# A change to a kernel

A Trainium2 kernel in raw Bass. Each change is traced through the code before it is run; then its result is given, and at the end why.

## The inputs

From the reference program:

~~~python
D_MODEL = 1024
BATCH = 1
SEQ = 1024
DEPTH = 1
D_MIX = 2 * D_MODEL
D_POOL = D_MIX // 2
D_MLSTM = D_MIX - D_POOL
POOL_WINDOWS = (2, 4, 8, 16)
N_POOL_GROUPS = len(POOL_WINDOWS)
POOL_GROUP_DIM = D_POOL // N_POOL_GROUPS
N_HEADS = 4
HEAD_DIM = D_MLSTM // N_HEADS
QKV_BLOCK = 4
N_QKV_BLOCKS = D_MLSTM // QKV_BLOCK
CONV_WIDTH = 5
CHUNK = 128
N_DIRS = 2
EPS = 1e-6
NEG_INF = -1e30
D_MIX_2 = D_MODEL
HEAD_DIM_2 = 64
W_A = D_MIX_2 // 4
W_B = D_MIX_2 // 4
W_C = D_MIX_2 - W_A - W_B
N_HEADS_A = W_A // HEAD_DIM_2
N_Q_HEADS = W_C // HEAD_DIM_2
GQA_GROUP = 4
N_KV_HEADS = N_Q_HEADS // GQA_GROUP
KV_W = N_KV_HEADS * HEAD_DIM_2
CONV_WIDTH_2 = 31
CONV_PAD = CONV_WIDTH_2 // 2
WINDOW = 128
BLOCK = 128
N_BUCKETS = 32
MAX_DISTANCE = 128
LN_EPS = 1e-5
NEG_INF_2 = -1e30
DEEPNORM_ALPHA = (2 * DEPTH) ** 0.25
DEEPNORM_BETA = (8 * DEPTH) ** -0.25
SPLITS = (W_A, W_A, W_A,
          W_B, W_B, W_B,
          W_C, KV_W, KV_W, W_C)
_drawn_inputs = setup_inputs
def setup_inputs(seed=0):
    out = dict(first_inputs(seed))
    for name, value in second_inputs(seed + 1).items():
        if name != "x":
            out[name + "_2"] = value
    return out
def setup_inputs(seed=0):
    import zlib
    import numpy as np
    out = dict(_drawn_inputs(seed))
    spreads = {}
    factors = {'conv_b': 3.953,
     'ln_in_b_2': 2.77,
     'gmlp_ln_g_2': 8.0,
     'gmlp_ln_b_2': 53.043,
     'b_spatial_2': 6.273,
     'conv_b_2': 8.0,
     'conv_ln_g_2': 8.0,
     'conv_ln_b_2': 39.963,
     'attn_sink_2': 64.0,
     'rel_bias_2': 5.475,
     'post_ln_b_2': 2.737}
    for name, (base, spread) in spreads.items():
        noise = np.random.default_rng([zlib.crc32(name.encode()), seed]).standard_normal(out[name].shape)
        drawn = base * np.exp(spread * noise) if base else spread * noise
        out[name] = __import__('jax').numpy.asarray(drawn.astype(out[name].dtype))
    for name, factor in factors.items():
        out[name] = (out[name] * factor).astype(out[name].dtype)
    return out
~~~

## The kernel

This version passes the check below. Parts that the changes do not touch are left out, as marked.

~~~python
from contextlib import ExitStack
import numpy as np
import concourse.bass as bass
from concourse import mybir
F32 = mybir.dt.float32
F32R = mybir.dt.float32r
ALU = mybir.AluOpType
ACT = mybir.ActivationFunctionType
AX_X = mybir.AxisListType.X
P = 128
S = 1024
D = 1024
NT = S // P
KT = D // P
HALF = 512
CW = 256
# ... lines 17 to 22 left out
NH = 4
HD = 256
TAPS = 5
NU = NH * NT * 2
ROWS = 2 * NH * NT
AUG = HD + 1
TAPS2 = 31
PAD2 = TAPS2 // 2
# ... lines 31 to 34 left out
BAND = 3 * P
# ... lines 36 to 69 left out
def chunk_plan():
    plan = []
    for g in range(4):
        plan += [("w_in", g, "f"), ("w_in", 4 + g, "f")]
# ... lines 74 to 80 stand in the diff
    plan += [("w_out_2", c, "o") for c in range(4)]
    return plan
def build(nc, I, out):
    plan = chunk_plan()
    size = {"f": 4, "t": 8, "o": 8}
    first = [0]
    for _, _, layout in plan:
        first.append(first[-1] + size[layout])
    NCH = len(plan)
# ... lines 90 to 105 stand in the diff
        "w_in_2": I["w_in_2"][0], "w_out_2": I["w_out_2"][0],
    }
    x_v = I["x"][0].rearrange("(t p) d -> p t d", p=P)
    out_v = out[0].rearrange("(t p) d -> p t d", p=P)
    hpool_d = nc.dram_tensor("hpool", [P, NT, D], F32).ap()
    smz_d = nc.dram_tensor("smz", [P, KT, S], F32).ap()
# ... lines 112 to 117 left out
    with ctx:
# ... lines 119 to 133 left out
        (u_hi, u_lo, qT0, qT1, kt0, kt1, v0, v1, ST0, ST1, Wb, yt1, tmpj, smzb, h2, Q, y2a, _q, y2b, glu, _h, agb) = region(
            2 * SL,
            [("u_hi", [P, KT, S], F32R), ("u_lo", [P, KT, S], F32R)],
            [("qT0", [P, 2, S], F32), ("qT1", [P, 2, S], F32),
             ("kt0", [P, NT, HD], F32), ("kt1", [P, NT, HD], F32),
             ("v0", [P, NT, AUG], F32), ("v1", [P, NT, AUG], F32),
# ... lines 140 to 146 left out
        xr, yp_hi, um, ym_hi, x2_hi, res = region(
            SL, [("xr", [P, NT, D], F32)], [("yp_hi", [P, KT, S], F32R)], [("um", [P, KT, S], F32)],
            [("ym_hi", [P, KT, S], F32R)], [("x2_hi", [P, KT, S], F32R)], [("res", [P, NT, D], F32)])
        yp_lo, cc, ym_lo, x2_lo, y2c = region(
# ... lines 151 to 157 left out
        def y2(j, part):
            if j < 4:
                return y2a[:, (j + 2) % 4, part, :]
            return (y2b, y2c)[j // 2 - 2][:, j % 2, part, :]
        (_k, vrow, vrow2, junk, relst, hot,
         px, pta, ptb, sz, yr, pw,
         hst,
# ... lines 165 to 171 stand in the diff
            8976,
            [("_k", [P, 4 * XPAD], F32), ("vrow", [V_CW2, P], F32), ("vrow2", [V_N - V_CW2, P], F32), ("junk", [P, D], F32),
             ("relst", [8, RELS], F32), ("hot", [33, RELS], F32)],
            [("px", [P, 2, XPAD], F32), ("pta", [P, XPAD], F32), ("ptb", [P, XPAD], F32),
             ("sz", [P, 2, S], F32), ("yr", [P, 2, HALF], F32), ("pw", [P, 2, 2, CW], F32)],
            [("hst", [P, NT, HALF], F32)],
            [("cva", [P, 2, S], F32), ("mzs", [P, 2, HALF], F32), ("bd", [P, KT, P], F32),
             ("bt", [P, 3, KT, P], F32), ("wg", [P, 24, 2, 8], F32), ("ga", [P, 16, 32], F32)],
            [("hc0", [P, NT, HD], F32), ("Pm", [P, 2, P], F32), ("kwb", [P, 2, HD], F32), ("bdh", [P, 2, P], F32),
             ("Amat", [P, KT, P], F32), ("hc1", [P, NT, HD], F32), ("Cst", [P, 2, 2, AUG], F32),
             ("tmpi", [P, 2, AUG], F32), ("yt0", [P, HALF], F32),
             ("gs", [P, 2, 2, NH, NT], F32), ("nM", [ROWS, P], F32), ("cols", [P, 5, ROWS], F32)],
# ... lines 184 to 190 stand in the diff
            [("_a", [P, 5 * S], F32), ("wsr", [P, 4, P], F32), ("wsT", [P, 4, P], F32), ("sg", [P, 2, HALF], F32),
             ("bb", [P, 2, P], F32), ("bsb", [P, 2, P], F32)],
            [("pog", [P, D], F32), ("pob", [P, D], F32)],
# ... lines 194 to 203 left out
        VT = sb("VT", [P, V_N])
# ... lines 205 to 210 left out
        rs = sb("rs", [P, NT])
# ... lines 212 to 217 left out
        v2_ = sb("v2_", [P, NT])
# ... lines 219 to 221 left out
        rcx = sb("rcx", [P, 2, 2])
        bank = [ctx.enter_context(nc.psum_tensor(f"bank{i}", [P, 512], F32)) for i in range(4)]
        wide = [ctx.enter_context(nc.psum_tensor(f"wide{m}", [P, S], F32)) for m in range(2)]
# ... lines 225 to 231 stand in the diff
            "t_intra t_h t_x2 t_sp t_cv t_vt t_sc t_pt t_pv "
            "v_chain v_vec v_var v_xn v_ulo v_px v_yr v_ylo v_hp v_glu v_conv v_gs v_r v_rif v_cols v_hw v_C "
            "v_tot v_h v_hn v_y1 v_h2 v_lnv v_nmr v_xh v_x2lo v_bnv v_ln2 v_ug v_sp v_yab v_cv2 v_s v_rc "
            "v_o v_cg v_pT v_y2lo v_r2 v_gain v_out "
# ... lines 236 to 242 stand in the diff
        block = ctx.enter_context(nc.Block())
        def unit(n):
            h, p, d = n // 16, n % 16 // 2, n % 2
# ... lines 246 to 248 left out
            return h * 14 + p * 2 + d
        FILL = {m: (m,) for m in range(12)}
        TURN = {7: 0, 9: 1, 11: 2, 13: 3}
# ... lines 252 to 264 stand in the diff
            return g, n, p, lo, min(NT, n + 2) - lo
        def piece(i):
            g, hf, p = i // 4, i % 4 // 2, i % 2
# ... lines 268 to 271 left out
        def y_tile(n):
# ... lines 273 to 275 left out
            g, hf, p, _ = piece(n - 8)
            return gated[g][:, p, hf * HALF:(hf + 1) * HALF], 4 + 2 * g + p, hf
        @block.sync
        def _(sp_):
            def wt(w):
                name, c, layout = plan[w]
                if w >= 1:
                    sp_.wait_ge(s["w_lo"], w)
                if layout == "o":
                    k = c // 2 * HALF
                    sp_.dma_start(wraw[:, :, :].rearrange("p (k b) n -> p k (b n)", b=2), sources[name][k:k + HALF, :].rearrange("(k p) n -> p k n", p=P)
                                  [:, :, c % 2 * HALF:(c % 2 + 1) * HALF]).then_inc(s["l_wraw"], 16)
                    return
                sp_.dma_start(wraw[:, :, :], sources[name].rearrange("(k p) n -> p k n", p=P)
                              [:, :, c * CW:(c + 1) * CW]).then_inc(s["l_wraw"], 16)
# ... lines 291 to 363 left out
            for n in range(16):
# ... lines 365 to 370 left out
                if n == 9:
                    sp_.wait_ge(s["v_r"], 1)
                    for d in range(2):
                        for a in range(2):
                            sp_.dma_start(rms8[32 * d:32 * d + 4, a, :],
                                          rp[32 * d:32 * d + 32, a:a + 1]
                                          ).then_inc(s["l_am"], 16)
                if n == 11:
                    sp_.wait_ge(s["v_r"], 2)
                    for d in range(2):
                        sp_.dma_start(rpc[32 * d:32 * d + 32, 0:1],
                                      rms8[32 * d:32 * d + 4, 3, :]).then_inc(s["l_am"], 16)
                if n == 13:
                    sp_.wait_ge(s["v_r"], 3)
# ... lines 385 to 421 stand in the diff
            sp_.dma_start(wsr[:, :, :], I["w_spatial_2"][0].rearrange("h i j -> i h j")).then_inc(s["l_rows2"], 16)
            for h in range(4):
                sp_.dma_start(bsb[64 * (h % 2):64 * (h % 2) + 64, h // 2, :],
                              I["b_spatial_2"][0, h].partition_broadcast(64)).then_inc(s["l_rows2"], 16)
            wt(W_KV)
            wt(W_Q0)
            sp_.wait_ge(s["a_k"], 2)
            sp_.dma_start(kB[64:128, :], kA[0:64, :]).then_inc(s["l_kB"], 16)
            sp_.dma_start(kB[0:64, :], kA[64:128, :]).then_inc(s["l_kB"], 16)
# ... lines 431 to 448 left out
            sp_.wait_ge(s["t_gemm"], first[W_O2])
# ... lines 450 to 455 left out
            sp_.dma_start(pog[:, :], I["post_ln_g_2"].partition_broadcast(P)).then_inc(s["l_po"], 16)
# ... lines 457 to 469 left out
        def _(g_):
            def split(w):
                g_.wait_ge(s["l_wraw"], 16 * (w + 1))
                if w != W_2:
                    if w >= 2:
                        g_.wait_ge(s["t_gemm"], done(w - 2))
                    g_.tensor_copy(whi[w % 2][:, :, :], wraw[:, :, :]).then_inc(s["w_hi"], 1)
                g_.wait_ge(s["w_hi"], w + 1)
                g_.tensor_tensor(wlo[w % 2][:, :, :], wraw[:, :, :], whi[w % 2][:, :, :].bitcast(F32),
                                 ALU.subtract).then_inc(s["w_lo"], 1)
# ... lines 480 to 508 left out
            def weighted_keys(n):
                _, p, d, ck, r = unit(n)
# ... lines 511 to 519 left out
                g_.tensor_tensor(brd(q), brd(q), msk[:, :, :], ALU.add).then_inc(s["g_br"], 1)
# ... lines 521 to 524 left out
                g_.tensor_tensor(y, y, smzb[:, :], ALU.mult).then_inc(s["g_ymul"], 1)
# ... lines 526 to 532 left out
            def units(h):
                g_.wait_ge(s["a_hq"], 12 * h + 8)
                g_.wait_ge(s["v_cols"], 1)
                for n in range(16 * h, 16 * h + 16):
                    _, _, _, ck, _ = unit(n)
# ... lines 538 to 540 left out
                    if n >= 2:
                        g_.wait_ge(s["t_intra"], n - 1)
                    g_.tensor_tensor(Pm[:, n % 2, :], STs[h % 2][:, ck, :], Wb[:, n % 2, :], ALU.mult
                                     ).then_inc(s["g_P"], 1)
# ... lines 545 to 563 left out
            for n in range(4 * NH - 5, 4 * NH):
                gate_low(n)
            split(W_OM + 2)
            def gain(t, half):
                g_.wait_ge(s["l_ln"], 48)
# ... lines 569 to 588 stand in the diff
            g_.memset(glu[:, :, PAD2 + S:GPAD], 0.0).then_inc(s["g_init"], 1)
            g_.wait_ge(s["l_gb"], 32)
            g_.tensor_scalar(nsink[:, :], sink[:, :], -1.0, 1.0, ALU.mult, ALU.mult).then_inc(s["g_sk"], 1)
            for w in range(W_AV, W_CG1 + 1):
                split(w)
            parts = [0]
            def split_part(w, part):
                if part == 0:
                    g_.wait_ge(s["l_wraw"], 16 * (w + 1))
                    g_.wait_ge(s["t_gemm"], done(w - 2))
                ks = slice(2 * part, 2 * part + 2)
                g_.tensor_copy(whi[w % 2][:, ks, :], wraw[:, ks, :]).then_inc(s["g_part"], 1)
                parts[0] += 1
                g_.wait_ge(s["g_part"], parts[0])
                ins = g_.tensor_tensor(wlo[w % 2][:, ks, :], wraw[:, ks, :], whi[w % 2][:, ks, :].bitcast(F32),
                                       ALU.subtract)
                if part == 3:
                    ins.then_inc(s["w_lo"], 1)
            def sinks(x):
                g, _, p, _, _ = pair(x)
                g_.tensor_copy(sp[:, x % 2, :, BAND], nsink[:, 4 * g + 2 * p:4 * g + 2 * p + 2]
                               ).then_inc(s["g_sk"], 1)
            def scale_p(x):
                g, _, _, _, nb = pair(x)
                g_.wait_ge(s["v_rc"], x + 1)
                for i in range(2):
                    row = sp[:, x % 2, i, BAND - nb * P:BAND]
                    g_.tensor_scalar(row, row, rcx[:, x % 2, i:i + 1], 0.5 if g else 1.0, ALU.mult, ALU.mult
                                     ).then_inc(s["g_nm"], 1)
            g_.wait_ge(s["g_sk"], 1)
# ... lines 619 to 633 left out
            g_.wait_ge(s["l_po"], 32)
            for t in range(LATE_2):
                g_.wait_ge(s["a_out"], t + 1)
                g_.tensor_tensor(res[:, t, :], res[:, t, :], pob[:, :], ALU.add).then_inc(s["g_out"], 1)
        bank_of = {}
        @block.tensor
        def _(pe):
# ... lines 641 to 648 left out
            def ring_g(name, value):
                b = ring[0] % ring_n[0]
                ring[0] += 1
                return take(b, name, value)
            def ring_x(name, value):
                b = 4 + ring[1] % 4
                ring[1] += 1
                return take(b, name, value)
            def three(ps, pairs_hi_lo, k, nk):
                (ah, al), (bh, bl) = pairs_hi_lo
# ... lines 659 to 665 stand in the diff
                if layout == "o":
                    nk = 4
                    wh = wh[:, :, :].rearrange("p (k b) n -> p k (b n)", b=2)
                    wl = wl[:, :, :].rearrange("p (k b) n -> p k (b n)", b=2)
                pe.wait_ge(s["w_lo"], w + 1)
                if ps is None:
                    ps = ring_g(name, value)
                for k in ks:
                    if k >= nk:
                        break
                    if layout == "f":
                        mt, nh = feature_tile(w, i)
                        c, t = slice(mt * P, (mt + 1) * P), slice(nh * HALF, (nh + 1) * HALF)
# ... lines 679 to 685 stand in the diff
                                   ((hi[:, k, t], lo[:, k, t]), (wh[:, k, c], wl[:, k, c])), k, KT)
                    if k == nk - 1:
                        mm.then_inc(s["t_gemm"], 1)
                    if between:
                        between(k)
                return ps
# ... lines 692 to 835 left out
            def turn_h(h, i):
                n = 4 * h + i
                mt, nh = head_quarter(n)[0] % 2, head_quarter(n)[1]
                pe.wait_ge(s["v_hn"], NT * h + 4 * nh + 4)
                if h < NH - 1:
                    ps = fill("a_t1", n + 1)
                else:
                    ps = ring_x("v_y1", 12 + 2 * i + 1)
                for b in range(4):
                    mm = pe.transpose(ps[:, b * P:(b + 1) * P], hcs[h % 2][:, 4 * nh + b, mt * P:(mt + 1) * P],
                                      idn)
                mm.then_inc(s["t_h"], 1)
            def units(h):
# ... lines 849 to 851 left out
                for n in range(16 * h, 16 * h + 16):
                    _, p, d, ck, r = unit(n)
                    if p:
# ... lines 855 to 860 left out
                        mm.then_inc(s["t_inter"], 1)
# ... lines 862 to 866 left out
                    pe.wait_ge(s["g_P"], n + 1)
                    ps = take(4 + n % 4, "v_h", n + 1)
                    pe.matmul(ps[:, 0:AUG], Pm[:, n % 2, :], v[:, ck, :], start=True, stop=True
                              ).then_inc(s["t_intra"], 1)
                    if p < NT - 1:
                        m = upd_of(h, p, d)
                        pe.wait_ge(s["g_kw"], m + 1)
# ... lines 874 to 888 left out
                pe.transpose(ps[:, n * ROWS:(n + 1) * ROWS], r4[:, n, :], cst[0:ROWS, C_ID:C_ID + ROWS])
            pe.matmul(ps[:, 4 * ROWS:5 * ROWS], ones[0:ROWS, :], rn[:, :], start=True, stop=True
                      ).then_inc(s["t_rows"], 1)
# ... lines 892 to 934 stand in the diff
            for i in range(NT):
                group(W_AV, i, x2_hi, x2_lo, "a_av", i + 1)
            pe.wait_ge(s["l_rows2"], 80)
# ... lines 938 to 984 left out
            def pair_scores(x):
                g, n, p, lo, nb = pair(x)
# ... lines 987 to 994 left out
            def turn_p(x):
                _, _, _, _, nb = pair(x)
# ... lines 997 to 1003 left out
            def weigh(x):
                g, _, _, lo, nb = pair(x)
# ... lines 1006 to 1012 left out
            def side(n, ks=range(KT)):
                b = 2 + n % 2
                if n < 4:
                    w, i, name, value, hi, lo = W_CG1, n, "v_cg", n + 1, x2_hi, x2_lo
                elif n < 8:
                    w, i, name, value, hi, lo = W_Q1, n - 4, "a_q", n + 1, x2_hi, x2_lo
                else:
                    w, i, name, value, hi, lo = W_O2 + (n - 8) // NT, n % NT, "v_r2", n - 7, y2_hi, y2_lo
# ... lines 1021 to 1067 left out
        def filled(eng, t_name, t_value, name, value):
            eng.wait_ge(s[t_name], t_value)
            return bank[bank_of[name, value]]
        @block.vector
        def _(ve):
            count = [0]
            def mark(ins):
                count[0] += 1
                ins.then_inc(s["v_chain"], 1)
# ... lines 1077 to 1119 left out
            for g in range(4):
# ... lines 1121 to 1123 left out
                for m in range(2):
                    src, width = px[:, m, :], XPAD
                    for step in range(g + 1):
                        dst = (pta, ptb)[step % 2]
# ... lines 1128 to 1168 left out
            for j in range(KT):
# ... lines 1170 to 1176 left out
                for q in (0, 1, 3, 4):
                    sh = q - mid
                    a0, a1 = max(0, -sh), S - max(0, sh)
                    ins = ve.scalar_tensor_tensor(acc[:, a0:a1], um[:, j, a0 + sh:a1 + sh], tap(q), acc[:, a0:a1],
# ... lines 1181 to 1253 left out
            def mix_y(h, i):
                n = 4 * h + i
                j = V_MH + head_quarter(n)[0]
                if h == NH - 1:
                    ps = filled(ve, "t_h", n + 1, "v_y1", 12 + 2 * i + 1)
                    ve.wait_ge(s["a_t1"], n + 1)
# ... lines 1260 to 1266 stand in the diff
                ve.wait_ge(s["a_t1"], n + 1)
                y = yts[n % 2][:, :]
                ve.scalar_tensor_tensor(y, cc[:, jt, nh * HALF:(nh + 1) * HALF], VT[:, V_SK + jt:V_SK + jt + 1], y,
                                        ALU.mult, ALU.add).then_inc(s["v_y1"], 1)
            def state(h, n):
                _, p, d, ck, r = unit(n)
# ... lines 1273 to 1275 left out
                if p:
                    ve.wait_ge(s["t_inter"], upd_of(h, p - 1, d) + 1)
                    ve.wait_ge(s["v_C"], 2 * m - 2)
                elif h:
                    ve.wait_ge(s["t_inter"], 14 * h)
                for k in range(2):
                    pu = filled(ve, "t_upd", m + 1, "v_C", 2 * m + k + 1)
                    if p:
                        ins = ve.scalar_tensor_tensor(Cst[:, d, k, :], Cst[:, d, k, :], cols[:, 4, r:r + 1],
                                                      pu[:, 0:AUG], ALU.mult, ALU.add)
                    else:
                        ins = ve.tensor_copy(Cst[:, d, k, :], pu[:, 0:AUG])
                    ins.then_inc(s["v_C"], 1)
            def head_stats(h):
# ... lines 1290 to 1294 left out
                ve.tensor_scalar(v1_[:, :], mv[:, :, 1], EPS, None, ALU.add).then_inc(s["v_lnv"], 1)
            def total(h, n):
                _, p, d, _, _ = unit(n)
# ... lines 1298 to 1302 left out
            def output(h, n):
                _, p, d, at, _ = unit(n)
                ps = filled(ve, "t_intra", n + 1, "v_h", n + 1)
                acc, scale = hcs[h % 2][:, at, :], den[:, 1, d:d + 1]
                if p < NT // 2:
                    if n % 16 == 0 and h >= 2:
                        ve.wait_ge(s["t_h"], 4 * (h - 1))
                    ins = ve.tensor_scalar(acc, ps[:, 0:HD], scale, None, ALU.mult)
                else:
                    ve.wait_ge(s["v_h"], n - 2)
                    ins = ve.scalar_tensor_tensor(acc, ps[:, 0:HD], scale, acc, ALU.mult, ALU.add)
                ins.then_inc(s["v_h"], 1)
            def units(h):
                for q in range(8 * h, 8 * h + 8):
                    n = 2 * q
                    _, p, _, _, r0 = unit(n)
# ... lines 1319 to 1354 left out
            ve.wait_ge(s["v_cols"], 1)
            for h in range(NH):
                units(h)
# ... lines 1358 to 1368 stand in the diff
                ve.tensor_scalar(v1_[:, t:t + 1], mv[:, t, 1:2], eps, None, ALU.add).then_inc(s["v_lnv"], 1)
                mark(ve.scalar_tensor_tensor(h2[:, t, :], h2[:, t, :], mv[:, t, 0:1], gain[:, :],
# ... lines 1371 to 1382 stand in the diff
                chain(ve.tensor_scalar(v2_[:, t:t + 1], v2_[:, t:t + 1], LN_EPS / D, EPS * LN_EPS, ALU.mult, ALU.add))
                if t < NT - 1:
# ... lines 1385 to 1391 stand in the diff
                ps = filled(ve, "t_x2", n + 1, "v_x2lo", n + 1)
# ... lines 1393 to 1419 stand in the diff
            ve.wait_ge(s["g_init"], 7)
            def conv2(q0, q1):
                for q in range(q0, q1):
                    for m in range(2):
                        src, acc = glu[:, m, q:q + S], wide[m][:, :]
                        w = VT[:, V_CW2 + 2 * q + m:V_CW2 + 2 * q + m + 1]
                        if q == 0:
                            ins = ve.tensor_scalar(acc, src, w, VT[:, V_CB2 + m:V_CB2 + m + 1], ALU.mult, ALU.add)
                        else:
                            ve.wait_ge(s["v_cv2"], 2 * q + m - 1)
                            dst = cacc[:, m, :] if q == TAPS2 - 1 else acc
                            ins = ve.scalar_tensor_tensor(dst, src, w, acc, ALU.mult, ALU.add)
                        ins.then_inc(s["v_cv2"], 1)
            def row_roots(value):
# ... lines 1434 to 1436 left out
                ve.tensor_scalar(v1_[:, :], mv[:, :, 1], LN_EPS, None, ALU.add).then_inc(s["v_lnv"], 1)
                ve.wait_ge(s["a_sd"], value)
# ... lines 1439 to 1494 left out
            def pair_scores(x):
                g, n, p, _, nb = pair(x)
# ... lines 1497 to 1510 left out
            def gate_out(x):
                g, n, p, _, _ = pair(x)
# ... lines 1513 to 1564 left out
            def final_norm(t):
# ... lines 1566 to 1574 left out
                ins = ve.reciprocal(rs[:, t:t + 1], sd[:, t:t + 1])
# ... lines 1576 to 1593 left out
        def _(ac):
# ... lines 1595 to 1730 left out
            def weight(n):
                _, _, d, _, r = unit(n)
# ... lines 1733 to 1764 left out
            def units(h):
                weight(16 * h)
                for n in range(16 * h, 16 * h + 16):
                    _, p, d, _, r = unit(n)
# ... lines 1769 to 1801 left out
            ac.activation(r4[:, 0, :], nM[:, :], ACT.Exp, bias=rpc[:, 0:1]).then_inc(s["a_r"], 1)
            ac.activation(r4[:, 1, :], rb[:, :], ACT.Exp).then_inc(s["a_r"], 1)
            ac.activation(r4[:, 2, :], r4[:, 3, :], ACT.Exp, bias=rpc[:, 1:2]).then_inc(s["a_r"], 1)
            ac.activation(rpc[:, 2:3], rpc[:, 0:1], ACT.Exp, bias=rpc[:, 1:2]).then_inc(s["a_r"], 1)
# ... lines 1806 to 1810 left out
            for h in range(NH):
                units(h)
            ac.wait_ge(s["v_lnv"], NH)
            root(sd[:, :], v1_[:, :])
# ... lines 1815 to 1821 stand in the diff
                              accum_out=(ss, ssb)[half][:, t:t + 1]).then_inc(s["a_ss2"], 1)
            def root_h(t):
                ac.wait_ge(s["v_lnv"], NH + t + 1)
                root(sd[:, t:t + 1], v1_[:, t:t + 1])
            def high_x2(*ns):
                for n in ns:
                    hf, j = n // 8, n % 8
# ... lines 1829 to 1868 stand in the diff
            for n in range(4):
                ps = filled(ac, "t_gemm", first[W_KV] + n + 1, "a_k" if n < 2 else "a_vt", n % 2 + 1)
                sl = slice((n % 2) * HALF, (n % 2 + 1) * HALF)
                if n < 2:
                    ac.activation(kA[:, sl], ps[:, :], ACT.Copy).then_inc(s["a_k"], 1)
                else:
                    ac.activation(qT2[:, 0, sl], ps[:, :], ACT.Copy).then_inc(s["a_vt"], 1)
                if n == 1:
                    ac.wait_ge(s["v_lnv"], NH + NT + 1)
                    root(sd[:, :], v1_[:, :])
            ps = filled(ac, "t_vt", 1, "a_wsT", 1)
            ac.wait_ge(s["v_glu"], 4)
            ac.activation(wsT[:, :, :], ps[:, :].rearrange("p (h i) -> p h i", h=4), ACT.Copy).then_inc(s["a_wsT"], 1)
# ... lines 1882 to 1890 left out
            def features(w, i, dst, base, f):
                m, nh = feature_tile(w, i)
                ps = filled(ac, "t_gemm", first[w] + i + 1, "a_f", base + i + 1)
                ac.activation(dst[:, m, nh * HALF:(nh + 1) * HALF], ps[:, :], f).then_inc(s["a_f"], 1)
            def high_y2(n):
# ... lines 1896 to 1900 left out
                ac.activation(y2(j, 0)[:, hf * HALF:(hf + 1) * HALF], src, ACT.Copy).then_inc(s["a_y2hi"], 1)
# ... lines 1902 to 1928 left out
            def weights(x):
                nb = pair(x)[4]
                ac.wait_ge(s["g_sk"], x + 2)
                for i in range(2):
                    ac.wait_ge(s["v_s"], 2 * x + i + 1)
                    row = sp[:, x % 2, i, BAND - nb * P:BAND + 1]
# ... lines 1935 to 1991 left out
~~~

## The check

Each version is built for the chip and then run in the instruction-level simulator with its race detector on. The run must end, and the outputs must be finite and agree with the reference within bounds. A version can fail by a data race, a semaphore race, a deadlock, NaN or inf, wrong values, a read of memory that it has not written, or a refusal by the build. The simulator fills memory that was never written with NaN and refuses most reads of bytes that still belong to an earlier tile.

## Change 1, to the kernel above

~~~diff
--- before.py
+++ after.py
@@ -74,7 +74,7 @@
     plan += [("w_out_pool", c, "o") for c in (0, 2, 1, 3)]
     plan += [("w_in", 8 + h, "f") for h in range(4)]
     plan += [("w_in", 12 + h, "f") for h in range(4)]
-    plan += [("w_out_m", c, "t") for c in range(4)]
+    plan += [("w_out_m", c, "o") for c in (0, 2, 1, 3)]
     plan += [("w_in_2", 3, "f"), ("w_in_2", 4, "f"), ("w_in_2", 1, "t"), ("w_in_2", 8, "f"),
              ("w_in_2", 6, "f"), ("w_in_2", 0, "f"), ("w_in_2", 2, "f"), ("w_in_2", 9, "f"),
              ("w_in_2", 5, "f"), ("w_in_2", 10, "f"), ("w_in_2", 7, "f")]
@@ -90,16 +90,29 @@
     W_POOL, W_OP, W_MX, W_MZ, W_OM, W_2 = 0, 8, 12, 16, 20, 24
     (W_BA, W_BB, W_AV, W_KV, W_Q0, W_AU, W_AG, W_CG0, W_BG, W_CG1, W_Q1) = range(W_2, W_2 + 11)
     W_O2 = W_2 + 11
-    PAIR = [(2, t) for t in range(5)] + [(3, t) for t in range(4)]
-    PAIR += [(2, 5), (3, 4), (2, 6), (3, 5), (2, 7), (3, 6), (3, 7)]
-    NORM_AT = {22: (0,), 23: (1,), 24: (2,), 25: (3,), 27: (4,), 29: (5,), 31: (6, 7)}
-    LATE, LATE_2 = 3, 6
+    ORDER = (0, 1, 4, 5, 2, 3, 6, 7)
+    PAIR = [(2, 0), (2, 1), (2, 2), (3, 0), (2, 3), (3, 1), (2, 4), (3, 2),
+            (2, 5), (3, 3), (2, 6), (3, 4), (2, 7), (3, 5), (3, 6), (3, 7)]
+    LATE_2 = 6
     def out_order():
-        return [(c, t) for c in range(2) for t in range(NT)] + PAIR
+        return [(0, t) for t in ORDER] + [(1, t) for t in range(NT)] + PAIR
+    def done_out(c, t):
+        return first[W_OM] + 1 + out_order().index((c, t))
+    def summed(c, t):
+        if c == 0:
+            return 1 + ORDER.index(t)
+        return (9 if c == 1 else 17) + t
+    X2_GROUPS = [(0, 0), (0, 1), (1, 0), (1, 1), (0, 2), (0, 3), (1, 2), (1, 3)]
+    def x2_count(w, i):
+        if w - W_2 < 2:
+            return X2_GROUPS.index((w - W_2, i)) + 1
+        return first[w] - first[W_2] + i + 1
     TAIL = [(c, t) for c in range(2) for t in range(4)] + [(c, t) for t in range(4, NT) for c in range(2)]
     def done(w):
         if w - W_OM in (2, 3):
-            return first[W_OM] + 1 + max(i for i, (c, _) in enumerate(out_order()) if c == w - W_OM)
+            return done_out(w - W_OM, NT - 1)
+        if w == W_BA:
+            return first[W_2] + x2_count(W_BA, 3)
         return first[w + 1]
     sources = {
         "w_in": I["w_in"][0], "w_out_pool": I["w_out"][0][0:D, :], "w_out_m": I["w_out"][0][D:2 * D, :],
@@ -165,7 +178,7 @@
          cva, mzs, bd, bt, wg, ga,
          hc0, Pm, kwb, bdh, Amat, hc1, Cst, tmpi, yt0, gs, nM, cols,
          rif, rl, rb, r4, rz, rp, rpc, rms8, rn,
-         hm, gob, lgb, lbb, sqj,
+         _y, gob, lgb, lbb, sqj,
          kA, kB, vt, qT2, rbias, sp, pT,
          _a, wsr, wsT, sg, bb, bsb,
          pog, pob) = region(
@@ -184,7 +197,7 @@
             [("rif", [ROWS, 2, P], F32), ("rl", [ROWS, P], F32), ("rb", [ROWS, P], F32),
              ("r4", [ROWS, 4, P], F32), ("rz", [ROWS, P], F32), ("rp", [ROWS, 2], F32),
              ("rpc", [ROWS, 4], F32), ("rms8", [36, 4, NT], F32), ("rn", [ROWS, ROWS], F32)],
-            [("hm", [P, 2, NT, CW], F32), ("gob", [P, D], F32), ("lgb", [P, D], F32), ("lbb", [P, D], F32),
+            [("_y", [P, 4, HALF], F32), ("gob", [P, D], F32), ("lgb", [P, D], F32), ("lbb", [P, D], F32),
              ("sqj", [P, HALF], F32)],
             [("kA", [P, S], F32), ("kB", [P, S], F32), ("vt", [P, NT, P], F32), ("qT2", [P, 2, S], F32),
              ("rbias", [P, 4, BAND], F32), ("sp", [P, 2, 2, SPW], F32), ("pT", [P, 2, BAND], F32)],
@@ -225,7 +238,7 @@
         bank += [wide[i // 2][:, i % 2 * 512:(i % 2 + 1) * 512] for i in range(4)]
         names = (
             "l_wraw l_cst l_mask l_hot l_rows l_wn l_gb l_wg l_pw0 l_pw1 l_xh0 l_xh1 l_h0 l_h1 l_h2 l_h3 "
-            "l_smz l_br0 l_br1 l_br2 l_br3 l_am l_ln l_rows2 l_rb0 l_rb1 l_kB l_po "
+            "l_smz l_sml l_br0 l_br1 l_br2 l_br3 l_am l_ln l_rows2 l_rb0 l_rb1 l_kB l_po "
             "o_rel o_band o_h0 o_h1 o_mz0 o_mz1 o_sp0 o_sp1 o_out "
             "w_hi w_lo "
             "t_vec t_x t_gemm t_mix t_bt t_gate t_rows t_hw t_st t_upd t_inter "
@@ -236,7 +249,7 @@
             "a_rel a_ss a_sd a_uhi a_px a_sz a_yhi a_um a_c a_mz a_bt a_r a_hq a_st a_W a_tmp a_t1 "
             "a_ymhi a_ss2 a_x2hi a_q a_av a_wsT a_glu a_k a_f a_cs "
             "a_p a_pT a_cg a_y2hi a_vt a_out "
-            "g_init g_bd g_bdh g_br g_P g_kw g_ymul g_ymlo g_gob g_xh g_out g_part g_nm g_sk"
+            "g_init g_bd g_bdh g_br g_P g_kw g_ymul g_ymlo g_gob g_out g_part g_nm g_sk"
         ).split()
         s = {n: sem(n) for n in names}
         l_x = [sem(f"l_x{i}") for i in range(NT)]
@@ -252,13 +265,13 @@
         GATE_MUL = {16 * h + m + 2: 4 * (h - 1) + i for h in range(1, NH) for m, i in TURN.items()}
         GATE_LOW = {16 * h + m + 3: 4 * (h - 1) + i for h in range(1, NH) for m, i in TURN.items()}
         def feature_tile(w, i):
-            return (i % 2, i // 2) if w in (W_POOL, W_BA, W_Q1) else (i // 2, i % 2)
+            return (i % 2, i // 2) if w in (W_POOL, W_BA, W_BB, W_Q1) else (i // 2, i % 2)
         def head_quarter(n):
             return (2 * (n // 4) + n % 2, n % 4 // 2) if n >= 12 else (n // 2, n % 2)
         def yt_last(i):
             return hc0[:, 2 * i:2 * i + 2, :].rearrange("p a b -> p (a b)")
         def smz_last(i):
-            return qT0[:, i // 2, (i % 2) * HALF:(i % 2 + 1) * HALF]
+            return v0[:, :, :].rearrange("p a b -> p (a b)")[:, i * HALF:(i + 1) * HALF]
         def pair(x):
             g, n, p = x // 16, x % 16 // 2, x % 2
             lo = max(0, n - 1)
@@ -385,37 +398,43 @@
                     sp_.dma_start(nm_t.ap(), nM[:, :]).then_inc(s["o_rel"], 16)
             sp_.wait_ge(s["o_mz0"], 128)
             sp_.wait_ge(s["o_mz1"], 128)
-            for n in range(16):
+            def gate_rows(n):
+                dst = smzb[:, :] if n < 12 else smz_last(n - 12)
+                j, nh = head_quarter(n)
+                sp_.dma_start(dst, smz_d[:, j, nh * HALF:(nh + 1) * HALF]
+                              ).then_inc(s["l_smz" if n < 12 else "l_sml"], 16)
+            def load_h2(t):
+                sp_.dma_start(h2[:, t:t + 2, :], hpool_d[:, t:t + 2, :]).then_inc(s[f"l_h{t // 2}"], 16)
+            for n in range(12):
                 if n == 0:
                     sp_.wait_ge(s["t_gate"], 1)
                     sp_.wait_ge(s["a_c"], KT)
-                elif n <= 12:
+                else:
                     sp_.wait_ge(s["g_ymul"], n)
-                if n == 12:
-                    sp_.wait_ge(s["t_inter"], 3 * 14)
-                dst = smzb[:, :] if n < 12 else smz_last(n - 12)
-                j, nh = head_quarter(n)
-                sp_.dma_start(dst, smz_d[:, j, nh * HALF:(nh + 1) * HALF]).then_inc(s["l_smz"], 16)
-            sp_.wait_ge(s["g_kw"], 3 * 14)
-            sp_.dma_start(kt0[:, :, :], hpool_d[:, :, 0:CW]).then_inc(s["l_h0"], 16)
+                gate_rows(n)
+                if n == 8:
+                    sp_.wait_ge(s["t_intra"], 48)
+                    sp_.wait_ge(s["g_kw"], 3 * 14)
+                    load_h2(0)
+                    load_h2(4)
+                    for k in range(12, 16):
+                        gate_rows(k)
             sp_.wait_ge(s["a_W"], NU)
             wt(W_OM + 2)
-            sp_.wait_ge(s["t_h"], 16)
-            sp_.dma_start(hm[:, 1, :, :], hpool_d[:, :, CW:2 * CW]).then_inc(s["l_h1"], 16)
-            sp_.wait_ge(s["g_ymlo"], 16)
-            sp_.dma_start(hm[:, 0, :, :], hpool_d[:, :, 2 * CW:3 * CW]).then_inc(s["l_h2"], 16)
+            sp_.wait_ge(s["t_intra"], NU)
+            load_h2(2)
+            sp_.wait_ge(s["g_kw"], 4 * 14)
+            load_h2(6)
             sp_.dma_start(gob[:, :], I["norm_out_g"].partition_broadcast(P)).then_inc(s["l_ln"], 16)
             sp_.dma_start(lgb[:, :], I["ln_in_g_2"].partition_broadcast(P)).then_inc(s["l_ln"], 16)
+            sp_.wait_ge(s["t_h"], 16)
             sp_.dma_start(lbb[:, :], I["ln_in_b_2"].partition_broadcast(P)).then_inc(s["l_ln"], 16)
             wt(W_OM + 3)
-            sp_.wait_ge(s["v_h2"], 2 * NT)
-            sp_.dma_start(hm[:, 1, :, :], hpool_d[:, :, 3 * CW:4 * CW]).then_inc(s["l_h3"], 16)
             wt(W_2)
-            wt(W_2 + 1)
             for t in range(NT):
+                if t == 5:
+                    wt(W_2 + 1)
                 sp_.wait_ge(s["v_xh"], t + 1)
-                if t < LATE:
-                    sp_.wait_ge(s["g_xh"], t + 1)
                 sp_.dma_start(res_d[:, t, :], h2[:, t, :]).then_inc(s["o_sp0" if t < 3 else "o_sp1"], 16)
             wt(W_AV)
             sp_.wait_ge(s["a_ss2"], 2 * NT)
@@ -569,20 +588,14 @@
                 g_.wait_ge(s["a_ss2"], NT * half + t + 1)
                 sl = slice(half * HALF, (half + 1) * HALF)
                 g_.tensor_tensor(h2[:, t, sl], h2[:, t, sl], gob[:, sl], ALU.mult).then_inc(s["g_gob"], 1)
-            def offset(t, scaled, row, name):
-                g_.wait_ge(s[scaled], t + 1)
-                g_.tensor_tensor(h2[:, t, :], h2[:, t, :], row[:, :], ALU.add).then_inc(s[name], 1)
-            for t in range(6):
+            for t in range(NT):
                 gain(t, 0)
-            split(W_OM + 3)
-            gain(6, 0)
-            gain(7, 0)
-            gain(0, 1)
-            for t in range(1, NT - 1):
+                if t == 2:
+                    split(W_OM + 3)
+            for t in range(NT - 1):
                 gain(t, 1)
-                if t - 1 < LATE:
-                    offset(t - 1, "v_xh", lbb, "g_xh")
-            split(W_2)
+                if t == 4:
+                    split(W_2)
             split(W_BB)
             g_.wait_ge(s["o_sp0"], 48)
             g_.memset(glu[:, :, 0:PAD2], 0.0).then_inc(s["g_init"], 1)
@@ -659,7 +672,7 @@
                 pe.matmul(ps, al, bh, start=(k == 0), stop=False)
                 pe.matmul(ps, ah, bl, start=False, stop=False)
                 return pe.matmul(ps, ah, bh, start=False, stop=(k == nk - 1))
-            def group(w, i, hi, lo, name, value, between=None, ks=range(KT), ps=None):
+            def group(w, i, hi, lo, name, value, between=None, ks=range(KT), ps=None, part=0, parts=1):
                 _, _, layout = plan[w]
                 wh, wl = whi[w % 2], wlo[w % 2]
                 nk = KT
@@ -679,7 +692,8 @@
                         mm = three(ps[:, :], ((wh[:, k, c], wl[:, k, c]), (hi[:, k, t], lo[:, k, t])), k, KT)
                     elif layout == "o":
                         j, t = plan[w][1] // 2 * 4 + k, slice(i * P, (i + 1) * P)
-                        mm = three(ps[:, :], ((hi(j)[:, t], lo(j)[:, t]), (wh[:, k, :], wl[:, k, :])), k, nk)
+                        mm = three(ps[:, :], ((hi(j)[:, t], lo(j)[:, t]), (wh[:, k, :], wl[:, k, :])),
+                                   part * nk + k, parts * nk)
                     else:
                         c, t = slice(0, CW), slice(i * P, (i + 1) * P)
                         mm = three(ps[:, 0:CW],
@@ -892,43 +906,46 @@
             del free[1:]
             for h in range(NH):
                 units(h)
-            pe.wait_ge(s["g_ymlo"], 11)
-            early = [group(W_OM, i, ym_hi, ym_lo, "v_h2", i + 1, ks=range(0, 6)) for i in range(4)]
-            pe.wait_ge(s["g_ymlo"], 12)
-            for i in range(2):
-                turn_h(NH - 1, i)
-            for i in range(4, 6):
-                early.append(group(W_OM, i, ym_hi, ym_lo, "v_h2", i + 1, ks=range(0, 6), ps=ring_x("v_h2", i + 1)))
-            for i in range(2, 4):
-                turn_h(NH - 1, i)
-            pe.wait_ge(s["g_ymlo"], 14)
+            m_hi = lambda j: ym_hi[:, j, :]
+            m_lo = lambda j: ym_lo[:, j, :]
+            pe.wait_ge(s["g_ymlo"], 8)
+            for i, (c, t) in enumerate(out_order()[:8]):
+                group(W_OM, t, m_hi, m_lo, "v_h2", i + 1)
+                for q in {2: (0, 1), 3: (2, 3)}.get(i, ()):
+                    turn_h(NH - 1, q)
+            pe.wait_ge(s["g_ymlo"], 16)
+            for t in range(NT):
+                group(W_OM + 1, t, m_hi, m_lo, "v_h2", summed(1, t))
             def turn_x2(n):
                 hf, j = n // 8, n % 8
                 pe.wait_ge(s["v_xh"], 4 * hf + 4)
-                pe.wait_ge(s["g_xh"], LATE)
                 ps = ring_x("v_x2lo", n + 1)
                 for i in range(4):
                     mm = pe.transpose(ps[:, i * P:(i + 1) * P], h2[:, 4 * hf + i, j * P:(j + 1) * P], idn)
                 mm.then_inc(s["t_x2"], 1)
-            for i, (c, t) in enumerate(out_order()):
-                if i == 4:
-                    pe.wait_ge(s["g_ymlo"], 16)
-                if i < 6:
-                    group(W_OM, i, ym_hi, ym_lo, "v_h2", i + 1, ks=range(6, KT), ps=early[i])
+            begun = {}
+            for i, (c, t) in enumerate(PAIR):
+                if c == 2:
+                    begun[t] = group(W_OM + 2, t, m_hi, m_lo, "v_h2", summed(3, t), part=0, parts=2)
                 else:
-                    group(W_OM + c, t, ym_hi, ym_lo, "v_h2", i + 1)
-                for n in {28: (0, 1), 29: (2, 3), 31: (4, 5, 6, 7)}.get(i, ()):
+                    group(W_OM + 3, t, m_hi, m_lo, "v_h2", summed(3, t), part=1, parts=2, ps=begun[t])
+                for n in {13: (0, 1), 14: (2, 3, 4, 5), 15: (6, 7)}.get(i, ()):
                     turn_x2(n)
             pe.wait_ge(s["v_x2lo"], 8)
-            for i in range(2):
-                group(W_BA, i, x2_hi, x2_lo, "a_glu", i + 1)
-            for n in range(8, 16):
+            for w, i in X2_GROUPS[0:4]:
+                n = x2_count(W_2 + w, i)
+                group(W_2 + w, i, x2_hi, x2_lo, "a_glu", n)
+            for n in range(8, 11):
                 turn_x2(n)
-            pe.wait_ge(s["v_x2lo"], 16)
-            for i in range(2, 4):
-                group(W_BA, i, x2_hi, x2_lo, "a_glu", i + 1)
-            for i in range(4):
-                group(W_BB, i, x2_hi, x2_lo, "a_glu", 5 + i)
+            ps = ring_g("a_glu", 5)
+            for k in range(KT):
+                pe.wait_ge(s["v_x2lo"], KT + k + 1)
+                group(W_BA, 2, x2_hi, x2_lo, "a_glu", 5, ks=range(k, k + 1), ps=ps)
+                if k + 11 < 16:
+                    turn_x2(k + 11)
+            for w, i in X2_GROUPS[5:]:
+                n = x2_count(W_2 + w, i)
+                group(W_2 + w, i, x2_hi, x2_lo, "a_glu", n)
             ring_n[0] = 3
             for b in range(4, 8):
                 last[b] = ("v_cv2", 2 * TAPS2)
@@ -1260,7 +1277,7 @@
                     y = yt_last(i)
                     ve.scalar_tensor_tensor(y, ps[:, :], VT[:, j:j + 1], y, ALU.mult, ALU.add).then_inc(s["v_y1"], 1)
                     ve.wait_ge(s["v_y1"], 12 + 2 * i + 1)
-                    ve.wait_ge(s["l_smz"], 16 * 16)
+                    ve.wait_ge(s["l_sml"], 64)
                     ve.tensor_tensor(y, y, smz_last(i), ALU.mult).then_inc(s["v_y1"], 1)
                     return
                 jt, nh = head_quarter(n)
@@ -1358,11 +1375,26 @@
             roots(NH - 1)
             for t in range(NT):
                 norm_h(NH - 1, t)
-            for i in range(4):
-                mix_y(NH - 1, i)
+            def sum_h(c, t):
+                if c == 0:
+                    ve.wait_ge(s[f"l_h{t // 2}"], 16)
+                elif c == 1:
+                    ve.wait_ge(s["v_h2"], summed(0, t))
+                ps = filled(ve, "t_gemm", done_out(c, t), "v_h2", summed(c, t))
+                r = h2[:, t, c // 2 * HALF:(c // 2 + 1) * HALF]
+                ve.tensor_tensor(r, ps[:, :], r, ALU.add).then_inc(s["v_h2"], 1)
+            sum_h(0, ORDER[0])
+            sum_h(0, ORDER[1])
+            mix_y(NH - 1, 0)
+            mix_y(NH - 1, 1)
+            sum_h(0, ORDER[2])
+            mix_y(NH - 1, 2)
+            mix_y(NH - 1, 3)
+            for t in ORDER[3:]:
+                sum_h(0, t)
             def half_stats(t, half):
                 return ve.bn_stats(bn[:, t, half, :], h2[:, t, half * HALF:(half + 1) * HALF])
-            def tile_norm(t, eps, value, gain, bias, done_name, late):
+            def tile_norm(t, eps, value, gain, bias, done_name):
                 mark(half_stats(t, 1))
                 ve.wait_ge(s["v_chain"], count[0])
                 chain(ve.bn_aggr(mv[:, t, :], bn[:, t, :, :].rearrange("p b s -> p (b s)")))
@@ -1371,12 +1403,8 @@
                                              ALU.subtract, ALU.mult))
                 ve.wait_ge(s["a_sd"], value)
                 chain(ve.reciprocal(rs[:, t:t + 1], sd[:, t:t + 1]))
-                if t < late:
-                    ins = ve.tensor_scalar(h2[:, t, :], h2[:, t, :], rs[:, t:t + 1], None, ALU.mult)
-                else:
-                    ins = ve.scalar_tensor_tensor(h2[:, t, :], h2[:, t, :], rs[:, t:t + 1], bias[:, :],
-                                                  ALU.mult, ALU.add)
-                ins.then_inc(s[done_name], 1)
+                ve.scalar_tensor_tensor(h2[:, t, :], h2[:, t, :], rs[:, t:t + 1], bias[:, :],
+                                        ALU.mult, ALU.add).then_inc(s[done_name], 1)
             def norm_2(t):
                 ve.wait_ge(s["a_ss2"], NT + t + 1)
                 chain(ve.tensor_tensor(v2_[:, t:t + 1], ss[:, t:t + 1], ssb[:, t:t + 1], ALU.add))
@@ -1385,7 +1413,7 @@
                     ve.wait_ge(s["g_gob"], NT + t + 1)
                 else:
                     chain(ve.tensor_tensor(h2[:, t, HALF:D], h2[:, t, HALF:D], gob[:, HALF:D], ALU.mult))
-                tile_norm(t, v2_[:, t:t + 1], NT + NH + t + 1, lgb, lbb, "v_xh", LATE)
+                tile_norm(t, v2_[:, t:t + 1], NT + NH + t + 1, lgb, lbb, "v_xh")
             def low_x2(n):
                 hf, j = n // 8, n % 8
                 sl = slice(hf * HALF, (hf + 1) * HALF)
@@ -1393,27 +1421,32 @@
                 ve.wait_ge(s["a_x2hi"], n + 1)
                 ve.tensor_tensor(x2_lo[:, j, sl], ps[:, :], x2_hi[:, j, sl].bitcast(F32), ALU.subtract
                                  ).then_inc(s["v_x2lo"], 1)
-            for i, (c, t) in enumerate(out_order()):
-                if t == 0:
-                    ve.wait_ge(s[f"l_h{c}"], 16)
-                ps = filled(ve, "t_gemm", first[W_OM] + i + 1, "v_h2", i + 1)
-                staged = kt0[:, t, :] if c == 0 else hm[:, c % 2, t, :]
-                if c == 0 and t in (4, 5):
-                    ve.wait_ge(s["v_h2"], i)
-                ve.tensor_tensor(h2[:, t, c * CW:(c + 1) * CW], ps[:, 0:CW], staged, ALU.add
-                                 ).then_inc(s["v_h2"], 1)
-                if 16 <= i < 24:
-                    ve.wait_ge(s["g_gob"], i - 16 + 1)
-                    mark(half_stats(i - 16, 0))
-                for n in {30: (0, 1, 2, 3), 31: (4, 5, 6, 7)}.get(i, ()):
-                    low_x2(n)
-                for u in NORM_AT.get(i, ()):
-                    norm_2(u)
+            def first_stats(t):
+                ve.wait_ge(s["g_gob"], t + 1)
+                mark(half_stats(t, 0))
+            for t in range(NT):
+                sum_h(1, t)
+                if t >= 2:
+                    first_stats(t - 2)
+            for t in range(5):
+                sum_h(3, t)
+                if t < 2:
+                    first_stats(NT - 2 + t)
+                norm_2(t)
+            for n in range(4):
+                low_x2(n)
+            sum_h(3, 5)
+            for n in range(4, 8):
+                low_x2(n)
+            sum_h(3, 6)
+            sum_h(3, 7)
+            for t in range(5, NT):
+                norm_2(t)
             for n in range(8, 16):
                 low_x2(n)
             for n in range(4):
-                m, nh = n // 2, n % 2
-                ve.wait_ge(s["a_glu"], 4 + n + 1)
+                m, nh = feature_tile(W_BB, n)
+                ve.wait_ge(s["a_glu"], x2_count(W_BB, n))
                 gsl = glu[:, m, PAD2 + nh * HALF:PAD2 + (nh + 1) * HALF]
                 ve.tensor_tensor(gsl, gsl, sg[:, n % 2, :], ALU.mult).then_inc(s["v_glu"], 1)
             ve.wait_ge(s["v_glu"], 4)
@@ -1815,7 +1848,9 @@
             for n in range(4 * NH - 4, 4 * NH):
                 high_y(n)
             def square_h(t, half=1):
-                ac.wait_ge(s["v_h2"], 1 + out_order().index((2 * half + 1, t)))
+                if not (t or half):
+                    ac.wait_ge(s["t_h"], 16)
+                ac.wait_ge(s["v_h2"], summed(2 * half + 1, t))
                 if t or half:
                     ac.wait_ge(s["a_ss2"], NT * half + t)
                 ac.activation(sqj[:, 0:HALF], h2[:, t, half * HALF:(half + 1) * HALF], ACT.Square,
@@ -1829,40 +1864,42 @@
                     ps = filled(ac, "t_x2", n + 1, "v_x2lo", n + 1)
                     ac.activation(x2_hi[:, j, hf * HALF:(hf + 1) * HALF], ps[:, :], ACT.Copy
                                   ).then_inc(s["a_x2hi"], 1)
+            def glu_part(w, i):
+                n = x2_count(w, i)
+                m, nh = feature_tile(w, i)
+                ps = filled(ac, "t_gemm", first[W_2] + n, "a_glu", n)
+                if w == W_BA:
+                    ac.activation(glu[:, m, PAD2 + nh * HALF:PAD2 + (nh + 1) * HALF], ps[:, :], ACT.Copy
+                                  ).then_inc(s["a_glu"], 1)
+                else:
+                    if i >= 2:
+                        ac.wait_ge(s["v_glu"], i - 1)
+                    ac.activation(sg[:, i % 2, :], ps[:, :], ACT.Sigmoid).then_inc(s["a_glu"], 1)
             for t in range(NT):
                 square_h(t, 0)
-            square_h(0)
-            for t in range(1, 4):
+            for t in range(5):
                 square_h(t)
-                root_h(t - 1)
-            root_h(3)
-            square_h(4)
-            root_h(4)
-            square_h(5)
-            root_h(5)
+                root_h(t)
             high_x2(0, 1, 2, 3)
             ac.wait_ge(s["l_wraw"], 16 * (W_2 + 1))
             ac.wait_ge(s["t_gemm"], done(W_2 - 2))
             ac.activation(whi[W_2 % 2][:, :, :], wraw[:, :, :], ACT.Copy).then_inc(s["w_hi"], 1)
-            square_h(6)
-            square_h(7)
             high_x2(4, 5, 6, 7)
-            root_h(6)
-            root_h(7)
-            for n in range(4):
-                m, nh = feature_tile(W_BA, n)
-                if n == 0:
+            for t in range(5, NT):
+                square_h(t)
+                root_h(t)
+                if t == 5:
                     ac.wait_ge(s["o_sp0"], 48)
-                ps = filled(ac, "t_gemm", first[W_BA] + n + 1, "a_glu", n + 1)
-                ac.activation(glu[:, m, PAD2 + nh * HALF:PAD2 + (nh + 1) * HALF], ps[:, :], ACT.Copy
-                              ).then_inc(s["a_glu"], 1)
-                if n == 1:
-                    high_x2(*range(8, 16))
-            for n in range(4):
-                ps = filled(ac, "t_gemm", first[W_BB] + n + 1, "a_glu", 5 + n)
-                if n >= 2:
-                    ac.wait_ge(s["v_glu"], n - 1)
-                ac.activation(sg[:, n % 2, :], ps[:, :], ACT.Sigmoid).then_inc(s["a_glu"], 1)
+                    glu_part(W_BA, 0)
+                if t == 6:
+                    glu_part(W_BA, 1)
+            glu_part(W_BB, 0)
+            glu_part(W_BB, 1)
+            high_x2(*range(8, 16))
+            for i in range(2, 4):
+                glu_part(W_BA, i)
+            for i in range(2, 4):
+                glu_part(W_BB, i)
             for t in range(NT):
                 ps = filled(ac, "t_gemm", first[W_AV] + t + 1, "a_av", t + 1)
                 ac.activation(xn[:, t, :], ps[:, 0:CW], ACT.Gelu_apprx_tanh).then_inc(s["a_av"], 1)
~~~

### Trace

Step 1. The hunks, in diff order.
- Plan: `w_out_m` becomes four "o" chunks, c = 0, 2, 1, 3.
- Counting helpers: `ORDER`, `PAIR`, `done_out`, `summed`, `X2_GROUPS`, `x2_count`, `done`.
- Region: `hm` becomes `_y` with 2048 words per partition.
- Semaphores: `l_sml` is added and `g_xh` dropped.
- `feature_tile` gains W_BB; `smz_last` moves from `qT0` to `v0`.
- Sync: `gate_rows`, `load_h2` straight into `h2`, and moved waits on the norm rows and weights.
- GpSimd: `offset` goes and the splits move.
- Tensor: `group` takes part/parts; the W_OM, x2 and glu order is new.
- Vector: `sum_h`, `tile_norm`, the main loop and the glu loop.
- Scalar: `square_h`, `glu_part`, a new order.

Step 2. Weights. An "o" load takes rows from `c // 2 * HALF` and columns from `c % 2 * HALF`. Slots 0..3 therefore hold (rows 0, cols 0), (rows 512, cols 0), (rows 0, cols 512), (rows 512, cols 512). In `group`, `j = plan[w][1] // 2 * 4 + k` gives j bases 0, 4, 0, 4. `sum_h` writes half `c // 2`: c = 0 and 1 add into half 0, and c = 3 adds the PSUM sum of slots 2 and 3 into half 1. The callable form `hi(j)[:, t]` is met by `m_hi`. The product is complete.

Step 3. PSUM accumulation. Slot 2 runs `three` with k = 0..3 of 8 (start at 0, no stop); slot 3 runs 4..7 with stop at 7, in `begun[t]`. The ring call records `("v_h2", 17 + t)`, the key that `filled` looks up for c = 3. Each open sum owns its own bank, so no start flag clears another sum's bits, which the Trainium skill's PSUM page warns of.

Step 4. Counts. PE issues eight c = 0 tiles in `ORDER`, eight c = 1, then sixteen PAIR entries. Each increments `t_gemm` at `k == nk - 1`, 32 in all, equal to four chunks of 8. `done_out` follows that list. DVE increments `v_h2` as 1..8 in `ORDER`, 9..16, 17..24, as `summed` says. For c = 1, `summed(0, t)` is waited before the same half-row is added again.

Step 5. Can the ring stall? The ring's initial size is in omitted lines; four banks fit `bank[0..3]`. (2,4) then needs `v_h2` 17, from (3,0), issued earlier; (2,7) needs 20, from (3,3), also earlier. In the first eight, i = 4 needs `v_h2` 1. i = 7 needs 4, which DVE makes after `mix_y` 2 and 3; their turns are issued at i = 3. No cycle.

Step 6. `h2` over the old heads. If `h2` starts its list, as the old waits imply, its 8192 words lie over qT0, qT1, kt0, kt1, 2048 each, two rows apiece. Rows 0-1 and 4-5 load after `t_intra` 48 and `g_kw` 42. Unit 47's inter product is issued before its intra product, and the Trainium skill's TensorE page has matmuls complete in program order, so qT0 is free. Rows 2-3 wait `t_intra` NU, rows 6-7 wait `g_kw` 56. `sum_h` waits `l_h{t // 2}`, and loads 0, 2, 4, 6 each own one of these.

Step 7. `smz_last` in `v0`: 8 × 257 = 2056 words hold 4 × 512. Head 2's reads of v0 end by `t_intra` 48, since p = 7 makes no update. Four loads raise `l_sml` to 64, and `mix_y` waits for exactly 64. Rows 9..11 wait behind `t_intra` 48, but gate 8 sits at unit 57 and its row is issued before that wait, so the queue does not starve GpSimd.

Step 8. Norm rows. With `_y` at 0..2048 (hc0), `gob` is 2048..3072, over Pm, kwb and bdh; `lgb` is 3072..4096, over Amat; `lbb` and `sqj` lie in hc1. Pm and kwb are closed by `t_intra` NU and `g_kw` 56. Who last reads Amat is in omitted lines; the queue has passed `a_W` NU, which covers it if `weight` is that reader. hc1 is closed by `t_h` 16 before `lbb`, and `square_h(0, 0)` waits the same before `sqj`. `yt_last` in hc0 is no longer overwritten by staging.

Step 9. Does x2 overwrite ym while PE still reads it? `high_x2(0)` begins after the turns behind PAIR 13. Still to run are (3,6) and (3,7), which read columns 768..1023; n < 8 writes columns 0..511. Every tile with t ≤ 3 was issued by PAIR 9. The bytes are disjoint, and the upper half waits `v_xh` 8, which follows all sums.

Step 10. Cycle hunt over the tail. GpSimd's `split(W_OM + 3)` after gain 2 needs all sixteen groups; group 15 needs `v_h2` 12, which DVE reaches after `first_stats(0)`, needing only gain 0. `split(W_2)` after gain(4,1) needs the Scalar copy, which follows `high_x2(0..3)`, and those need `v_xh` 4 only. `low_x2(0..3)` follows `norm_2(4)`, needing gain(4,1), issued before that split. Turns 4..7 need `v_x2lo` 1..4. `split(W_BB)` needs gains 5 and 6, from squares 5 and 6; Scalar stops between them for W_BA group 0, which needs only `split(W_2)`. Sync loads W_BB at t = 5 after `v_xh` 5. All advance.

Step 11. Glu. PE's order gives `x2_count` 1..8: BA0, BA1, BB0, BB1, BA2, BA3, BB2, BB3. Scalar increments `a_glu` in that order. The first four use tokens 0..511 for both weights, covered by `v_x2lo` 8. BA2 waits `KT + k + 1` before each k and increments only at k = 7; turn k + 11 needs `v_x2lo` k + 8, already met. DVE multiplies BB n after `x2_count(W_BB, n)`, and `sg` slot reuse waits `v_glu` i - 1. `done(W_BA)` is `first[W_2]` + 6, the true last BA group, so AV's split is safe.

Step 12. Glu over `h2` rows 0..2: the writes wait `o_sp0` 48. The pad memsets touch columns 0..60 of those rows; PE reads these in turn 0, issued before (3,7), whose count `split(W_BB)` waited for.

Step 13. `tile_norm` now reads `lbb` on every row. `l_ln` 48 reaches DVE through `g_gob`, whose producer waited for it. Names `LATE`, `offset` and `g_xh` vanish from every printed use.

Step 14. Weighing. No printed line yields a fault. The riskiest new access is the early `load_h2(0)` and `load_h2(4)` over qT0 and kt0 while head 3 runs, closed by `sp_.wait_ge(s["t_intra"], 48)` and `sp_.wait_ge(s["g_kw"], 3 * 14)`. What remains open is region layout and Amat's reader, in omitted lines. The forecast is that the version passes.

Verdict before the run: it passes the check (chance of passing: 82 in 100).

### Result

The version passed the check. It also gave the right result on a Trainium2 chip.

## Why change 1 passed

A near version failed with a semaphore race:

~~~text
SemaphoreRace: Pool (I-936) waits for semaphore $116 l_smz >= 192, which can be met by SP (I-227) (incremented it to 192) and also by SP (I-231) (incremented it to 256): on hardware the wait may pass after either.
~~~

From that version to this one:

~~~diff
--- before.py
+++ after.py
@@ -239,5 +239,5 @@
         names = (
             "l_wraw l_cst l_mask l_hot l_rows l_wn l_gb l_wg l_pw0 l_pw1 l_xh0 l_xh1 l_h0 l_h1 l_h2 l_h3 "
-            "l_smz l_br0 l_br1 l_br2 l_br3 l_am l_ln l_rows2 l_rb0 l_rb1 l_kB l_po "
+            "l_smz l_sml l_br0 l_br1 l_br2 l_br3 l_am l_ln l_rows2 l_rb0 l_rb1 l_kB l_po "
             "o_rel o_band o_h0 o_h1 o_mz0 o_mz1 o_sp0 o_sp1 o_out "
             "w_hi w_lo "
@@ -250,5 +250,5 @@
             "a_ymhi a_ss2 a_x2hi a_q a_av a_wsT a_glu a_k a_f a_cs "
             "a_p a_pT a_cg a_y2hi a_vt a_out "
-            "g_init g_bd g_bdh g_br g_P g_kw g_ymul g_ymlo g_gob g_xh g_out g_part g_nm g_sk"
+            "g_init g_bd g_bdh g_br g_P g_kw g_ymul g_ymlo g_gob g_out g_part g_nm g_sk"
         ).split()
         s = {n: sem(n) for n in names}
@@ -402,5 +402,6 @@
                 dst = smzb[:, :] if n < 12 else smz_last(n - 12)
                 j, nh = head_quarter(n)
-                sp_.dma_start(dst, smz_d[:, j, nh * HALF:(nh + 1) * HALF]).then_inc(s["l_smz"], 16)
+                sp_.dma_start(dst, smz_d[:, j, nh * HALF:(nh + 1) * HALF]
+                              ).then_inc(s["l_smz" if n < 12 else "l_sml"], 16)
             def load_h2(t):
                 sp_.dma_start(h2[:, t:t + 2, :], hpool_d[:, t:t + 2, :]).then_inc(s[f"l_h{t // 2}"], 16)
@@ -417,6 +418,6 @@
                     load_h2(0)
                     load_h2(4)
-            for n in range(12, 16):
-                gate_rows(n)
+                    for k in range(12, 16):
+                        gate_rows(k)
             sp_.wait_ge(s["a_W"], NU)
             wt(W_OM + 2)
@@ -1277,5 +1278,5 @@
                     ve.scalar_tensor_tensor(y, ps[:, :], VT[:, j:j + 1], y, ALU.mult, ALU.add).then_inc(s["v_y1"], 1)
                     ve.wait_ge(s["v_y1"], 12 + 2 * i + 1)
-                    ve.wait_ge(s["l_smz"], 16 * 16)
+                    ve.wait_ge(s["l_sml"], 64)
                     ve.tensor_tensor(y, y, smz_last(i), ALU.mult).then_inc(s["v_y1"], 1)
                     return
~~~

The easiest place to break was the count for the gate rows. All 16 used to share `l_smz`, protected there by `elif n <= 12:` with its wait on `g_ymul`: row 12 was issued only after the twelfth multiply, which is row 11's use.

The near version dropped that wait. It issued rows 12 to 15 straight after row 11, still on `l_smz`. The message gives Pool's wait for 192 (12 × 16) as reachable by the DMA that made 192 and by the one that made 256 (16 × 16). The second is likely row 15's. The Trainium skill's DMA page states the rule: two DMAs in flight on one semaphore can fill each other's count, so Pool could multiply before row 11 has landed.

The passing line is `s["l_smz" if n < 12 else "l_sml"]`. Rows 0 to 11 stay one at a time behind `g_ymul`; rows 12 to 15 count on `l_sml`, whose only printed wait asks for all 64. The split also lets those rows move up behind row 8, where on `l_smz` they would add 64 too early. The version passed in the simulator and gave the right result on a chip; no chip run of the near version is shown.

The trace in hindsight. The outcome was right. Step 7 checked that `l_sml` reaches 64 and is waited for in full, but never asked what sharing `l_smz` would do; step 14 ranked the `h2` loads as riskiest instead.

Step 10 is false where W_BA group 0 "needs only `split(W_2)`": PE first waits `v_x2lo` 8, and Scalar waits `o_sp0` 48 before that part. The same step says that `high_x2(0..3)` "need `v_xh` 4 only", which is also too short: on Scalar they come after `root_h(4)`, which needs `norm_2(4)` and so gain(4,1), issued before `split(W_2)`. All of these can be met, so the no-cycle finding stands.

Steps 5, 6 and 8 rested on unprinted ring size, region layout and Amat's reader; step 12's columns "0..60" rested on an unprinted `GPAD` and glu offset. The pass shows no fault the check could see there.

To carry over. When DMA loads are moved so that they can be in flight with earlier ones on the same semaphore, check whether the removed wait was what kept an intermediate count unambiguous; if so, the later loads can be ordered after the wait for that count or after the increments it counts, or be given their own semaphore, waited for at its full total.
